# A change to a kernel

A Trainium2 kernel in Tile. Each change is traced through the code before it is run; then its result is given, and at the end why.

## The inputs

From the reference program:

~~~python
D_MODEL = 1024
BATCH = 1
SEQ = 256
DEPTH = 2
N_MIXERS = 2
N_POOL_LAYERS = (DEPTH + 1) // 2
N_MOBA_LAYERS = DEPTH // 2
POOL_WINDOWS = (2, 4, 8, 16)
N_POOL_GROUPS = len(POOL_WINDOWS)
POOL_GROUP = D_MODEL // N_POOL_GROUPS
HEAD_DIM = 64
N_HEADS = D_MODEL // HEAD_DIM
MOBA_BLOCK = 256
MOBA_TOPK = 3
Q_CHUNK = 128
NUM_BUCKETS = 32
MAX_DISTANCE = 1024
D_FF = 4 * D_MODEL
EPS = 1e-6
DEPTH_2 = 1
N_META = 16
GDN_HEADS = D_MODEL // 256
GDN_DK = 128
GDN_DV = 128
FOX_HEADS = D_MODEL // 128
FOX_DH = 64
D_MIX = GDN_HEADS * GDN_DV + FOX_HEADS * FOX_DH
CONV_K = 4
CHUNK = 64
BLOCK_Q = 128
D_FF_2 = -(-8 * D_MODEL // (3 * 256)) * 256
MASK_VALUE = -1e30
GDN_QKV = 2 * GDN_HEADS * GDN_DK + GDN_HEADS * GDN_DV
IN_SIZES = (GDN_HEADS * GDN_DK, GDN_HEADS * GDN_DK, GDN_HEADS * GDN_DV, GDN_HEADS * GDN_DV,
            GDN_HEADS, GDN_HEADS,
            FOX_HEADS * FOX_DH, FOX_HEADS * FOX_DH, FOX_HEADS * FOX_DH, FOX_HEADS)
D_IN = sum(IN_SIZES)
def setup_inputs(seed=0):
    out = dict(first_inputs(seed))
    for name, value in second_inputs(seed + 1).items():
        if name != "x":
            out[name + "_2"] = value
    return out
def setup_inputs(seed=0):
    import zlib
    import numpy as np
    out = dict(_drawn_inputs(seed))
    spreads = {}
    factors = {'norm_mix': 6.763,
     'norm_mlp': 3.533,
     'pool_scale': 3.283,
     'attn_norm_w_2': 3.532,
     'gdn_norm_w_2': 22.208,
     'ffn_norm_w_2': 12.621,
     'final_norm_w_2': 23.117,
     'fgate_b_2': 2.99}
    for name, (base, spread) in spreads.items():
        noise = np.random.default_rng([zlib.crc32(name.encode()), seed]).standard_normal(out[name].shape)
        drawn = base * np.exp(spread * noise) if base else spread * noise
        out[name] = __import__('jax').numpy.asarray(drawn.astype(out[name].dtype))
    for name, factor in factors.items():
        out[name] = (out[name] * factor).astype(out[name].dtype)
    return out
~~~

## The kernel

This version passes the check below. Parts that the changes do not touch are left out, as marked.

~~~python
import numpy as np
import concourse.bacc as bacc
import concourse.bass as bass
import concourse.tile as tile
from concourse import mybir
from concourse.bass_utils import run_bass_kernel_spmd
F32 = mybir.dt.float32
F32R = mybir.dt.float32r
I32 = mybir.dt.int32
AF = mybir.ActivationFunctionType
ALU = mybir.AluOpType
AX = mybir.AxisListType
P = 128
D = 1024
KT = D // P
S = 256
NMETA = 16
T2 = NMETA + S
DFF = 4096
DFF2 = 2816
EPS = 1e-6
NEG = -1e30
POOL_WINDOWS = (2, 4, 8, 16)
PADW = 16
NH = 16
GH = 4
FH = 8
PIECE = 1024
RSQRT_MAGIC = 1597463007.0
T5_STARTS = [0, 1, 2, 3, 4, 5, 6, 7, 8, 9, 10, 11, 12, 13, 14, 15, 16, 21, 27, 35, 46, 59, 77, 99, 128, 166, 216]
B_BAND = 0
B_EDGE = 4 * 128
B_PREV = B_EDGE + 4 * PADW
B_N = B_PREV + 4 * PADW
# ... lines 35 to 40 stand in the diff
M_TRIU = M_FMASK + T2
M_GT = M_TRIU + 128
M_N = M_GT + 128
def shape_constants():
    bd = np.zeros((P, B_N), np.float32)
    mk = np.zeros((P, M_N), np.float32)
    i = np.arange(P)
    mk[:, M_TRIU:M_TRIU + P] = i[:, None] <= i[None, :]
    mk[:, M_GT:M_GT + P] = i[:, None] > i[None, :]
    for n in range(7):
        m = 1 << n
        same = (i[:, None] // (2 * m)) == (i[None, :] // (2 * m))
# ... lines 53 to 69 left out
    return np.eye(P, dtype=np.float32), bd, mk, onehot
V_NMIX0, V_NMLP0, V_NMIX1, V_NMLP1, V_ATT, V_FFN, V_C = 0, 1, 2, 3, 4, 5, 6
# ... lines 72 to 89 left out
def interleave(main, filler, ratio=None):
    owed = 0.0
    for r in main:
        owed += r if ratio is None else ratio
# ... lines 94 to 98 left out
def build(tc, a, out, dbg=None):
    nc = tc.nc
    vec, act, pe, pool, sp = nc.vector, nc.scalar, nc.tensor, nc.gpsimd, nc.sync
    from contextlib import ExitStack
    ctx = ExitStack()
    with ctx:
# ... lines 105 to 108 left out
        work = ctx.enter_context(tc.tile_pool(name="work", bufs=2))
# ... lines 110 to 121 left out
        def raw_piece(src, name):
            cols = src.shape[1]
            r = wraw.tile([P, 2048], F32, tag="raw", name=name)
            sp.dma_start(r[:, :cols], src)
            return r
        fences = []
        def set_fences():
            traced = nc.cur_bb.bb.instructions
            fences[:] = [next(i for i in reversed(traced) if i.engine == e)
                         for e in (mybir.EngineType.DVE, mybir.EngineType.Activation)]
        def later():
            st = ExitStack()
            for f in fences:
                st.enter_context(tc.issue_after(f))
            return st
        class Chunk:
            def __init__(self, src, name, raw=None, spare=0, inmraw=0):
                self.src, self.name, self.spare, self.inmraw = src, name, spare, inmraw
                self.pieces = {}
                self.raw = {}
                if raw is not None:
                    sp.dma_start(raw[2], src)
                    self.raw[0] = raw[2]
            def piece(self, i):
                if i not in self.pieces:
                    self.piece_hi(i)
                    self.piece_lo(i)
                return self.pieces[i]
            def piece_hi(self, i):
                c0 = i // 2 * 2048
                if c0 not in self.raw:
                    n = min(2048, self.src.shape[1] - c0)
                    self.raw[c0] = raw_piece(self.src[:, c0:c0 + n], f"{self.name}_r{c0}")
                r = self.raw[c0][:, i % 2 * PIECE:(i % 2 + 1) * PIECE]
                if i < self.spare or i < self.inmraw:
                    if i < self.inmraw:
                        both = p1.tile([P, 2048], F32R, tag="mraw", name=f"{self.name}_m{i}", bufs=2)
                    else:
                        both = big_tile(f"{self.name}_p{i}", F32R)
                    hi, lo = both[:, :PIECE], both[:, PIECE:2 * PIECE]
                else:
                    hi = wsp.tile([P, PIECE], F32R, tag="whi", name=f"{self.name}_h{i}")
                    lo = wsp.tile([P, PIECE], F32R, tag="wlo", name=f"{self.name}_l{i}")
                self.pieces[i] = (hi, lo)
                with later():
                    act.activation(hi, r, AF.Copy)
            def piece_lo(self, i):
                hi, lo = self.pieces[i]
                r = self.raw[i // 2 * 2048][:, i % 2 * PIECE:(i % 2 + 1) * PIECE]
                with later():
                    vec.tensor_tensor(lo, r, hi.bitcast(F32), ALU.subtract)
# ... lines 173 to 176 left out
        def split_chunk(src, name, spare=0):
            return Chunk(src, name, spare=spare)
        def mm3(ps, l, r, first, last):
            pe.matmul(ps, l[0], r[0], start=first, stop=False)
            pe.matmul(ps, l[0], r[1], start=False, stop=False)
            pe.matmul(ps, l[1], r[0], start=False, stop=last)
        x = const.tile([P, 2, D], F32, name="x")
        vecs = const.tile([P, 15 * KT], F32, name="vecs")
# ... lines 185 to 192 left out
        def vcol(v):
            return vecs[:, v * KT:(v + 1) * KT]
        def rsqrt_col(v, n, name, rows=P):
            y = work.tile([P, n], F32, tag=f"rs_y{n}", name=f"{name}_y", bufs=4)
            h = work.tile([P, n], F32, tag=f"rs_h{n}", name=f"{name}_h", bufs=2)
            t = work.tile([P, n], F32, tag=f"rs_t{n}", name=f"{name}_t", bufs=2)
            y, h, t = y[:rows], h[:rows], t[:rows]
            vec.tensor_scalar(y.bitcast(I32), v.bitcast(I32), -0.5, RSQRT_MAGIC, ALU.mult, ALU.add)
            vec.tensor_scalar(h, v, -0.5, None, ALU.mult)
            for _ in range(3):
                if n == 1:
                    vec.scalar_tensor_tensor(t, y, y, h, ALU.mult, ALU.mult)
                else:
                    vec.tensor_tensor(t, y, y, ALU.mult)
                    vec.tensor_tensor(t, t, h, ALU.mult)
                vec.scalar_tensor_tensor(y, t, 1.5, y, ALU.add, ALU.mult)
            return y
        def square_sum(src, ss, n, name, rows=P):
            sq = work.tile([P, 512], F32, tag="sq", name=f"{name}_sq{n}", bufs=1)
            act.activation(sq[:rows], src, AF.Square, accum_out=ss[:rows, n:n + 1])
        def ss_tile(name):
            return work.tile([P, 2], F32, tag="ss", name=f"{name}_ss", bufs=4)
        def row_rstd(ss, name, rows=P):
            v = work.tile([P, 1], F32, tag="ssv", name=f"{name}_v", bufs=4)
            vec.tensor_scalar(v[:rows], ss[:rows, 0:1], ss[:rows, 1:2], D * EPS, ALU.add, ALU.add)
            return rsqrt_col(v[:rows], 1, name, rows)
        def normed(xs, ss, name, rows=P):
            y = row_rstd(ss, name, rows)
            xn = big_tile(f"{name}_xn")[:rows, :D]
# ... lines 222 to 225 left out
        def sums_of(xs, name, rows=P):
            ss = ss_tile(name)
            for n in range(2):
                square_sum(xs[:, n * 512:(n + 1) * 512], ss, n, name, rows)
            return ss
# ... lines 231 to 237 left out
        def pair_scaled(tp, scale, shift, kt, name, rows=P):
            hf = work.tile([P, T2], F32, tag="prob", name=f"{name}_hf{kt}", bufs=4)
            hf = hf[:, :2 * P].rearrange("p (k n) -> p k n", k=2)[:, :, :rows]
            for k in range(2):
                o, src = hf[:, k], tp[:, (kt + k) % 4 * P:(kt + k) % 4 * P + rows]
                col = slice(kt + k, kt + k + 1)
                if shift is None:
                    act.activation(o, src, AF.Copy, scale=scale[:, col])
                else:
                    act.activation(o, src, AF.Identity, bias=shift[:, col], scale=scale[:, col])
            return hf
        def pair_split(hf, hi, lo, c0, kt, rows=P):
# ... lines 250 to 256 left out
        def hl_tiles(name, n):
            hi = big_tile(f"{name}_hi", F32R)[:, :KT * n].rearrange("p (k n) -> p k n", k=KT)
            lo = big_tile(f"{name}_lo", F32R)[:, :KT * n].rearrange("p (k n) -> p k n", k=KT)
# ... lines 260 to 262 left out
        p1 = p1ctx.enter_context(tc.tile_pool(name="p1", bufs=1))
        def t2k(name, bufs=8):
            return p1.tile([P, 512], F32, tag="t2k", name=name, bufs=bufs)
        cact = const.tile([P, KT], F32, name="cact")
        act.activation(cact, vcol(V_C), AF.Silu)
        modcol = [const.tile([P, 4 * KT], F32, name=f"modcol{i}") for i in range(2)]
        gates = {}
        COL_OF = {0: 0, 1: 1, 3: 2, 4: 3}
        def gate_tile(i, j):
            if (i, j) not in gates:
                gates[i, j] = p1.tile([P, D], F32, tag="gate", name=f"gate{i}{j}", bufs=2)
            return gates[i, j]
        def col_bias(i, s, hf, tp):
            j = COL_OF[s] * KT + hf * 4
            b0 = (V_B + i * 4 + COL_OF[s]) * KT + hf * 4
            dst = modcol[i][:, j:j + 4]
            vec.tensor_tensor(dst, tp[:, :4], vecs[:, b0:b0 + 4], ALU.add)
            if s in (1, 4):
                nv = (V_NMIX0, V_NMLP0, V_NMIX1, V_NMLP1)[2 * i + (s == 4)] * KT + hf * 4
                vec.scalar_tensor_tensor(dst, dst, 1.0, vecs[:, nv:nv + 4], ALU.add, ALU.mult)
        def mod_units(i, s):
            units = []
            for hf in range(2):
                st = {}
                def unit(q, hf=hf, st=st):
                    r = p1.tile([P, 2048], F32, tag="mraw", name=f"wm{i}{s}{hf}{q}", bufs=2)
                    sp.dma_start(r, a["w_mod"][i, s, hf, q])
                    if q == 0:
                        st["ac"] = t2k(f"macc{i}{s}{hf}")
                    ac = st["ac"]
                    for k in range(4):
                        kt = 4 * q + k
                        w = r[:, k * 512:(k + 1) * 512]
                        if kt == 0:
                            vec.tensor_scalar(ac, w, cact[:, kt:kt + 1], None, ALU.mult)
                        else:
                            vec.scalar_tensor_tensor(ac, w, cact[:, kt:kt + 1], ac, ALU.mult, ALU.add)
# ... lines 300 to 302 left out
                    if s in COL_OF:
                        for k in range(4):
                            pe.matmul(tp[:, k:k + 1], ac[:, k * P:(k + 1) * P], ones[:, 0:1], start=True, stop=True)
                        col_bias(i, s, hf, tp)
                    else:
                        pe.matmul(tp, ones, ac, start=True, stop=True)
# ... lines 309 to 311 left out
                        vec.tensor_tensor(gate_tile(i, j)[:, hf * 512:(hf + 1) * 512], tp, brow, ALU.add)
                units += [lambda u=unit: u(0), lambda u=unit: u(1)]
            return units
        def add_to_x(ps, tok, n, gate, ss, name):
# ... lines 316 to 318 left out
            if gate is None:
                vec.tensor_tensor(xs, ps, xs, ALU.add)
            else:
                tmp = t2k(f"{name}_t")
                vec.tensor_tensor(tmp, ps, gate[:, n * 512:(n + 1) * 512], ALU.mult)
                vec.tensor_tensor(xs, tmp, xs, ALU.add)
            if ss is not None:
                square_sum(xs, ss, n, name)
        VA = {mybir.EngineType.DVE, mybir.EngineType.Activation}
        def boundary(ac, gate, scale, shift, h, c0, name, final=None, ahead=None):
            with tc.manual_schedule(engines=VA | {mybir.EngineType.PE} if ahead else VA):
                ss = [ss_tile(f"{name}{t}") for t in range(2)]
                sq = [ss_tile(f"{name}q{t}") for t in range(2)] if final is not None else ss
                src = [x[:, t] for t in range(2)]
                if final is not None:
                    src = [big_tile(f"{name}_q{t}")[:, :D] for t in range(2)]
                xn = [big_tile(f"{name}_xn{t}")[:, :D] for t in range(2)]
                tps = [None, None]
                ys = {}
                def add(t, n):
                    c = slice(n * 512, (n + 1) * 512)
                    add_to_x(ac[t, n], t, n, gate, None, f"{name}{t}{n}")
                    if final is not None:
                        vec.tensor_tensor(src[t][:, c], x[:, t, c], final[:, c], ALU.mult)
                def squares(t, n):
                    c = slice(n * 512, (n + 1) * 512)
                    square_sum(x[:, t, c], ss[t], n, f"{name}{t}")
                    if final is not None:
                        square_sum(src[t][:, c], sq[t], n, f"{name}q{t}")
                def normalize(t):
                    y = row_rstd(ss[t], f"{name}{t}")
                    if final is not None:
                        v = work.tile([P, 1], F32, tag="ssw", name=f"{name}w{t}", bufs=4)
                        vec.tensor_scalar(v, sq[t][:, 0:1], sq[t][:, 1:2], 1024.0, ALU.add, ALU.mult)
                        vec.tensor_scalar(v, v, y, y, ALU.mult, ALU.mult)
                        vec.tensor_scalar(v, v, D * EPS, None, ALU.add)
                        y2 = rsqrt_col(v, 1, f"{name}z{t}")
                        vec.tensor_scalar(y, y, 32.0, None, ALU.mult)
                        ys[t] = y
                        vec.tensor_scalar(y2, y2, y, None, ALU.mult)
                        y = y2
                    z = work.tile([P, 1], F32, tag="y32", name=f"{name}y32{t}", bufs=4)
                    vec.tensor_scalar(z, y, 32.0, None, ALU.mult)
                    vec.tensor_scalar(xn[t][:, :512], src[t][:, :512], z, None, ALU.mult)
                    act.activation(xn[t][:, 512:], src[t][:, 512:], AF.Copy, scale=z)
                    tps[t] = [tp_tile(f"{name}_tp{t}{g}") for g in range(2)]
                    for kt in range(KT):
                        pe.transpose(tps[t][kt // 4][:, kt % 4 * P:(kt % 4 + 1) * P], xn[t][:, kt * P:(kt + 1) * P], ident)
                def scaled(t, kt):
                    return pair_scaled(tps[t][kt // 4], scale, shift, kt, f"{name}{t}")
                def split(hf, t, kt):
                    pair_split(hf, *h, c0 + t * P, kt)
# ... lines 371 to 382 stand in the diff
                    products(8)
                    w.piece_lo(2)
                    split(scaled(0, 0), 0, 0)
                    split(scaled(0, 2), 0, 2)
                    hf = scaled(0, 4)
                    hf2 = scaled(0, 6)
                    w.piece_hi(3)
                    add(1, 0)
                    squares(1, 0)
                    split(hf, 0, 4)
                    split(hf2, 0, 6)
                    add(1, 1)
                    squares(1, 1)
                    w.piece_lo(3)
                    normalize(1)
                    for kt in range(0, KT, 2):
                        split(scaled(1, kt), 1, kt)
                    set_fences()
                    return h
                normalize(0)
                add(1, 0)
                squares(1, 0)
                add(1, 1)
                hf = scaled(0, 0)
                squares(1, 1)
                split(hf, 0, 0)
                split(scaled(0, 2), 0, 2)
                hf = scaled(0, 4)
                hf2 = scaled(0, 6)
                normalize(1)
                split(hf, 0, 4)
                split(hf2, 0, 6)
                for kt in range(0, KT, 2):
                    split(scaled(1, kt), 1, kt)
            set_fences()
            if final is not None:
                with later():
                    for t in range(2):
                        vec.tensor_scalar(x[:, t], src[t], ys[t], None, ALU.mult)
            return h
        inorder = tc.manual_schedule(engines={mybir.EngineType.SP, mybir.EngineType.DVE, mybir.EngineType.Activation,
                                              mybir.EngineType.Pool})
        inorder.__enter__()
        rows0 = big_tile("rows0")
        pool.memset(rows0[:2, :D], 1.0)
        sp.dma_start(rows0[:1, :2 * D], a["rows0"][:, :2 * D])
        rows1 = big_tile("rows1")
        sp.dma_start(rows1[:1, :2 * D], a["rows0"][:, 2 * D:4 * D])
        rows2 = big_tile("rows2")
        sp.dma_start(rows2[:1, :D], a["rows0"][:, 4 * D:])
        bands = big_tile("bands")[:, :B_N]
        sp.dma_start(bands, a["bands"])
        cbc = t2k("cbc")[:, :2 * P].rearrange("p (k n) -> p k n", k=2)
        halves = [slice(hf * 512, (hf + 1) * 512) for hf in range(2)]
        def first_tiles(where, name):
            if where == "split":
# ... lines 439 to 442 left out
        class FirstHalf:
            def __init__(self, s, hf, where):
                self.s, self.hf = s, hf
                self.ac = t2k(f"macc0{s}{hf}")
                self.ws = []
                for q in range(2):
                    rr = first_tiles(where[q], f"wm0{s}{hf}{q}")
                    src = a["w_mod"][0, s, hf, q]
                    if where[q] == "split":
                        for g in range(2):
                            sp.dma_start(rr[g], src[:, g * PIECE:(g + 1) * PIECE])
                    else:
                        sp.dma_start(rr[2], src)
                    self.ws += [rr[k // 2][:, k % 2 * 512:(k % 2 + 1) * 512] for k in range(4)]
            def products(self, shared=True):
                ac, ws = self.ac, self.ws
                if not shared:
                    vec.tensor_scalar(ac, ws[0], cact[:, 0:1], None, ALU.mult)
                    for kt in range(1, 3):
                        vec.scalar_tensor_tensor(ac, ws[kt], cact[:, kt:kt + 1], ac, ALU.mult, ALU.add)
                    return
                act.activation(ac, ws[0], AF.Copy, scale=cact[:, 0:1])
                for kt in range(1, 3):
                    pr = t2k(f"mpr0{self.s}{self.hf}{kt}")
                    act.activation(pr, ws[kt], AF.Copy, scale=cact[:, kt:kt + 1])
                    pool.tensor_tensor(ac, ac, pr, ALU.add)
            def sums(self):
                for kt in range(3, KT - 2):
                    vec.scalar_tensor_tensor(self.ac, self.ws[kt], cact[:, kt:kt + 1], self.ac, ALU.mult, ALU.add)
            def rows(self, tp):
                n, src = {0: (1, rows1[:, :D]), 1: (2, rows0[:, :D]), 2: (1, rows1[:, D:2 * D])}[self.s]
                pe.matmul(tp, ones[:n], src[:n, halves[self.hf]], start=True, stop=False)
                for kt in range(KT - 2, KT):
                    pe.matmul(tp, cbc[:, kt - KT + 2], self.ws[kt], start=False, stop=False)
                pe.matmul(tp, ones, self.ac, start=False, stop=True)
            def cols(self, tp):
                for k in range(4):
                    c = slice(k * P, (k + 1) * P)
                    for kt in range(KT - 2, KT):
                        pe.matmul(tp[:, k:k + 1], self.ws[kt][:, c], cact[:, kt:kt + 1], start=kt == KT - 2, stop=False)
                    pe.matmul(tp[:, k:k + 1], self.ac[:, c], ones[:, 0:1], start=False, stop=True)
        def pair_rstd(ss, name):
            v = work.tile([P, 2], F32, tag="ssv2", name=f"{name}_v", bufs=2)
            for t in range(2):
                vec.tensor_scalar(v[:, t:t + 1], ss[t][:, 0:1], ss[t][:, 1:2], D * EPS, ALU.add, ALU.add)
            y = rsqrt_col(v, 2, name)
# ... lines 489 to 491 left out
        for hf in range(2):
            nwp.append(mm_tile(f"nw{hf}"))
            pe.matmul(nwp[hf], ones[:1], rows0[:1, D + hf * 512:D + (hf + 1) * 512], start=True, stop=True)
        ss = [sums_of(x[:, t], f"n0{t}") for t in range(2)]
        for k in range(2):
            act.activation(cbc[:, k], ones, AF.Copy, scale=cact[:, KT - 2 + k:KT - 1 + k])
        y = pair_rstd(ss, "n0")
        h0 = [big_tile(f"h0{t}")[:, :D] for t in range(2)]
        for hf, c in enumerate(halves):
# ... lines 501 to 503 left out
        def apply():
            s, c, tp = late.pop(0)
            for t in range(2):
                vec.tensor_tensor(h0[t][:, c], h0[t][:, c], tp, ALU.mult if s else ALU.add)
        def one(s, hf, where):
            half = FirstHalf(s, hf, where)
            half.products()
# ... lines 511 to 545 left out
        one(0, 0, ("raw", "split"))
        apply()
        wp = Chunk(a["w_pool"], "wpool", first_tiles("mraw", "wpool"))
        one(1, 1, ("split", "split"))
        apply()
        wp.piece(0)
        one(0, 1, ("split", "split"))
# ... lines 553 to 556 left out
        for hf, c in enumerate(halves):
# ... lines 558 to 563 left out
        g1[0].products()
# ... lines 565 to 569 left out
        g1[1].products()
# ... lines 571 to 573 left out
        sc2 = FirstHalf(4, 0, ("split", "split"))
        sh2 = FirstHalf(3, 0, ("split", "split"))
        sc2.products()
        ss = [ss_tile(f"pool{t}") for t in range(2)]
        for hf, c in enumerate(halves):
            if hf:
# ... lines 580 to 582 left out
                sh2.products()
            vec.tensor_tensor(gate_tile(0, 0)[:, c], gate_tile(0, 0)[:, c], g1p[hf], ALU.mult)
            for t in range(2):
                add_to_x(accs[t, hf], t, hf, gates[0, 0], ss[t], f"pool{t}{hf}")
# ... lines 587 to 589 left out
        y = pair_rstd(ss, "mlp0n")
        sc2b = FirstHalf(4, 1, ("split", "mraw"))
        sh2b = FirstHalf(3, 1, ("mraw", "raw"))
        wu0 = Chunk(a["w_up_0"][0], "wu00")
        sc2b.products()
        xn0 = []
        for t in range(2):
            xn = big_tile(f"mlp0_xn{t}")[:, :D]
# ... lines 598 to 600 left out
            for kt in range(KT):
# ... lines 602 to 607 left out
        sh2b.products(False)
# ... lines 609 to 612 left out
        mod0 = (modcol[0][:, 3 * KT:4 * KT], modcol[0][:, 2 * KT:3 * KT])
# ... lines 614 to 622 left out
        set_fences()
        pending = mod_units(0, 5) + [u for s in (1, 0, 2, 4, 3, 5) for u in mod_units(1, s)]
        def ride(left):
            if len(pending) > left:
                with later():
# ... lines 628 to 630 left out
        def ws_steps(w, h, ft, ps, c0=0, n=S):
            for kt in range(KT):
                mm3(ps, w(ft * PIECE + kt * P, P), hl(h, kt, slice(c0, c0 + n)), kt == 0, kt == KT - 1)
                if kt % 4 == 3:
                    yield
        def weights_stationary(w, h, ft, ps, c0=0, n=S):
            for _ in ws_steps(w, h, ft, ps, c0, n):
                pass
        def tm_steps(w, h, tok0, m, ps):
            for kt in range(KT):
                mm3(ps, hl(h, kt, slice(tok0, tok0 + m)), w(kt * 512, 512), kt == 0, kt == KT - 1)
                if kt % 2:
                    yield
        def token_major(w, h, tok0, m, ps):
            for _ in tm_steps(w, h, tok0, m, ps):
                pass
# ... lines 647 to 653 stand in the diff
                c = k * D + n * 512
                mm3(ac[t, n], aT(j, k, t), w(c, 512), j == 0 and k == 0, j == nchunk - 1 and k == kk - 1)
            for j in range(nchunk):
                w, kk = chunk(j)
                if j < nchunk - 1:
                    for k in range(kk):
                        for t in range(2):
                            for n in range(2):
                                one(j, w, k, t, n, kk)
                            yield j
                else:
                    for k in range(kk):
# ... lines 666 to 676 stand in the diff
                try:
                    next(gen)
                except StopIteration as e:
                    return e.value
        def prefetch(w, n=4):
            def go():
                for i in range(n):
                    w.piece(i)
            return go
        def mlp(i, h, w0, wn, at):
            def act2(src, name):
                r = t2k(f"{name}r")
                act.activation(r, src, AF.Relu)
                sq = t2k(f"{name}q")
                act.activation(sq, r, AF.Square)
                return sq
            def a_tile(j):
                return big_tile(f"a{i}{j}", F32R)[:, :2048].rearrange("p (h k n) -> p h k n", h=2, k=4)
            def up_first():
                w = w0
                ab = a_tile(0)
                for t in range(2):
                    ps = mm_tile(f"up{i}0{t}")
                    token_major(w, h, t * P, P, ps)
                    sq = act2(ps, f"up{i}0{t}")
                    tp = tp_tile(f"upt{i}{t}")
                    for k in range(4):
                        pe.transpose(tp[:, k * P:(k + 1) * P], sq[:, k * P:(k + 1) * P], ident)
# ... lines 705 to 708 left out
            def up(j):
                w = w0 if j == 0 else split_chunk(a[f"w_up_{i}"][j - i], f"wu{i}{j}")
                ab = a_tile(j)
                for pr in range(2):
# ... lines 713 to 717 left out
                    sq = act2(ps, f"up{i}{j}{pr}")
                    ks = slice(2 * pr, 2 * pr + 2)
                    h_ap = ab[:, 0, ks].rearrange("p k n -> p (k n)")
                    l_ap = ab[:, 1, ks].rearrange("p k n -> p (k n)")
                    vec.tensor_copy(h_ap, sq)
                    vec.tensor_tensor(l_ap, sq, h_ap.bitcast(F32), ALU.subtract)
                return ab
            acts = {0: up_first() if i else up(0)}
            def chunk(j):
                at(j)
                if j < 7:
                    acts[j + 1] = up(j + 1)
# ... lines 730 to 736 stand in the diff
            nm = work.tile([P, 1], F32, tag="pnmax", name=f"{name}_nm", bufs=4)
            sm = work.tile([P, 1], F32, tag="psum", name=f"{name}_s", bufs=4)
            rs = work.tile([P, 1], F32, tag="prs", name=f"{name}_rs", bufs=4)
            vec.tensor_tensor_reduce(out=p, in0=ps, in1=bias, scale=1.0, scalar=-3e38, op0=ALU.add, op1=ALU.max,
                                     accum_out=m)
            vec.tensor_scalar(nm, m, -1.0, None, ALU.mult)
            act.activation(p, p, AF.Exp, bias=nm, accum_out=sm)
            vec.reciprocal(rs, sm)
            vec.tensor_scalar(p, p, rs, None, ALU.mult)
            return p
        toep = dram.tile([NH, 384], F32, name="toep")
# ... lines 748 to 758 left out
        def attention(i, h, w0, wn):
            vt = big_tile("att_v")[:, :2 * D].rearrange("p (t d) -> p t d", t=2)
            qT = big_tile("att_q")[:, :KT * S].rearrange("p (k n) -> p k n", k=KT)
            kT = big_tile("att_k")[:, :KT * S].rearrange("p (k n) -> p k n", k=KT)
            ohl = hl_tiles("att_o", S)
            toep_ap = toep[:, :]
            def values(n):
                w = split_chunk(a["w_v"][n], f"wv{n}") if n else w0
                for t in range(2):
                    ps = mm_tile(f"v{n}{t}")
                    yield from tm_steps(w, h, t * P, P, ps)
                    act.activation(vt[:, t, n * 512:(n + 1) * 512], ps, AF.Copy)
                    ride(4)
            def project(half):
                for which, dst, sc in ((0, qT, 0.125), (1, kT, 1.0)):
                    w = split_chunk(a["w_qk"][2 * which + half], f"wqk{which}{half}")
                    for pr in range(2):
                        ps = mm_tile(f"qk{which}{half}{pr}")
                        for q in range(2):
                            yield from ws_steps(w, h, 2 * pr + q, ps[:, q * S:(q + 1) * S])
# ... lines 779 to 837 left out
            def filler():
                yield from values(1)
                yield from project(1)
# ... lines 841 to 843 left out
            def wo(j, t):
# ... lines 845 to 847 left out
                for n in range(2):
                    if j == 0:
                        wops[t, n] = acc_tile(f"wo{t}{n}")
                    for k in range(4):
                        mm3(wops[t, n], hl(ohl, 4 * j + k, ts), wos[j](k * D + n * 512, 512), j == 0 and k == 0,
# ... lines 853 to 856 left out
            wn.piece(0)
            wn.piece(1)
            for _ in wo(1, 0):
                pass
            last = next(i for i in reversed(nc.cur_bb.bb.instructions) if i.engine == mybir.EngineType.PE)
            def rest():
                for j in range(2):
                    steps = wo(j, 1)
                    while True:
                        with tc.issue_after(last):
# ... lines 867 to 871 left out
            return wops, rest()
# ... lines 873 to 879 left out
        def mods(i, which):
            return [modcol[i][:, c * KT:(c + 1) * KT] for c in (2 * which + 1, 2 * which)]
        wv0 = split_chunk(a["w_v"][0], "wv0")
        ac = mlp(0, mlp0_h, wu0, wv0, lambda j: None)
        h = boundary(ac, lambda: gates[0, 1], *mods(1, 0), hl_tiles("att1", S), 0, "att1")
        wu1 = Chunk(a["w_up0"], "wu10", inmraw=2)
        ac, rest = attention(1, h, wv0, wu1)
        while len(pending) > 4:
            ride(4)
        h = boundary(ac, lambda: gates[1, 0], *mods(1, 1), hl_tiles("mlp1", S), 0, "mlp1", ahead=(rest, wu1))
        def wide_row(src, name):
            row = big_tile(name)[:, :D]
            sp.dma_start(row, src.partition_broadcast(P))
            return row
        early = {}
        def meta(j):
            if j == 5:
                early["nf"] = wide_row(a["norm_final"], "nf")
                early["u"] = hl_tiles("u", T2)
                xm = big_tile("xm")[:NMETA, :D]
                sp.dma_start(xm, a["meta"])
# ... lines 901 to 911 stand in the diff
        sp.dma_start(masks, a["masks"])
        triu = masks[:, M_TRIU:M_TRIU + P]
        gt = masks[:, M_GT:M_GT + P]
        def t4(tag, name, bufs=1):
            return p2.tile([P, GH, P], F32, tag=tag, name=name, bufs=bufs)
        def row272(name):
            return work.tile([P, T2], F32, tag="prob", name=name, bufs=4)
        CH = [(0, NMETA), (NMETA, P), (NMETA + P, P)]
        qk = big_tile("gqk").rearrange("p (h n) -> p h n", h=8)
        vz = big_tile("gv")
        gq, gk = qk[:, 0:4], qk[:, 4:8]
# ... lines 923 to 926 left out
        fvm = zb[:NMETA, 1024:1536]
        act.activation(fvm, fvp, AF.Copy)
        for t in range(2):
            ps = mm_tile(f"fv{t}")
            token_major(wfv, u, NMETA + t * P, P, ps)
            act.activation(fv[:, t], ps, AF.Copy)
        wsr = row272("wsr")[:, :KT * 16]
        wsh = p2.tile([P, KT * 16], F32R, name="wsh")
        wsl = p2.tile([P, KT * 16], F32R, name="wsl")
# ... lines 936 to 941 left out
        for kt in range(KT):
            ks = slice(kt * 16, kt * 16 + 16)
            mm3(ps[:16, :T2], (wsh[:, ks], wsl[:, ks]), (uhi[:, kt], ulo[:, kt]), kt == 0, kt == KT - 1)
# ... lines 945 to 954 left out
        def gate_chain():
# ... lines 956 to 963 left out
            for i, n in ((slice(0, 1), NMETA), (slice(1, 3), P)):
                bias = grow[:n, 0:12].unsqueeze(1).broadcast_to([n, i.stop - i.start, 12])
                vec.tensor_tensor(zz[:n, i], tp[:n, i, 4:16], bias, ALU.add)
# ... lines 967 to 975 left out
            vec.scalar_tensor_tensor(zz, zz, 0.0, lg, ALU.max, ALU.add)
            vec.tensor_scalar(beta, beta, 1.0, None, ALU.add)
            vec.reciprocal(beta, beta)
# ... lines 979 to 993 left out
        def conv_proj(chunk, dst, ci):
            w = split_chunk(a["w_in"][ci], f"wi{chunk}")
            for h in range(4):
                ps = mm_tile(f"cp{chunk}{h}")[:, :T2]
                yield from ws_steps(w, u, h, ps, 0, T2)
                cw = convw[:, ci * 4 + h]
                cb = p2.tile([P, T2 + 4], F32, tag="conv_b", name=f"cb{chunk}{h}", bufs=2)
# ... lines 1001 to 1004 left out
                for j in range(3):
                    vec.scalar_tensor_tensor(y, cb[:, j:j + T2], cw[:, j:j + 1], y, ALU.mult, ALU.add)
            act.activation(dst, dst, AF.Silu)
            yield
        hold = [big_tile(f"hold{i}")[:, :2048].rearrange("p (s h n) -> p s h n", s=4, h=GH) for i in range(2)]
# ... lines 1010 to 1025 left out
        def tmp(name, i=None, tag="tmp", bufs=6):
            if i == 0:
                return p2.tile([P, GH, NMETA], F32, tag=f"{tag}0", name=name, bufs=min(bufs, 4))
# ... lines 1029 to 1052 left out
        def gdn_keys(i):
# ... lines 1054 to 1059 left out
            for h in range(GH):
                sq = work.tile([P, 512], F32, tag="sq", name=f"{nm}sq{h}", bufs=1)
                act.activation(sq[:c, :P], ktp[:c, h * P:(h + 1) * P], AF.Square,
                               accum_out=ssk[:c, i * GH + h:i * GH + h + 1])
            if i < 2:
                kd = st["kd"] = hold[0][:, i]
                vec.tensor_tensor(kd[:c], ps3(ktp, c, P), st["dec"][:c, :, c - 1:c].broadcast_to([c, GH, P]), ALU.mult)
            yield
        def gdn_norms():
            vec.tensor_scalar(ssk, ssk, EPS, None, ALU.add)
            rk = rsqrt_col(ssk, 3 * GH, "grk")
# ... lines 1071 to 1079 left out
        def gdn_system(i):
# ... lines 1081 to 1087 left out
            at = st["at"] = hold[1][:, i - 1] if i else tmp(f"{nm}at", 0, "at", 1)
# ... lines 1089 to 1092 left out
        def gdn_inverse(i):
# ... lines 1094 to 1102 left out
            N = st["N"] = hold[1][:, 1 + i] if i else tmp(f"{nm}N", 0, "N", 1)
# ... lines 1104 to 1106 left out
            while (1 << n) < c:
# ... lines 1108 to 1116 left out
                for up, dn in blocks:
# ... lines 1118 to 1126 left out
                for up, dn in blocks:
                    for h in range(GH):
                        pe.matmul(xps[dn, h], am[up, h, dn], T[up, h, :w], start=True, stop=True)
                    act.activation(X[dn, :, :w], xps[dn], AF.Copy)
                yield
                yps = ps3(acc_tile(f"{nm}Y{n}"), c, w)
                for up, dn in blocks:
                    for h in range(GH):
                        pe.matmul(yps[up, h], X[dn, h, :w], N[dn, h, dn], start=True, stop=True)
                    vec.tensor_tensor(N[up, :, dn], N[up, :, dn], yps[up], ALU.subtract)
                yield
                n += 1
        def gdn_values(i):
# ... lines 1140 to 1146 left out
            vs = st["vs"] = t4("vs", f"{nm}vs", 2) if i else hold[0][:, 2]
            vec.tensor_tensor(vs[:c], ps3(vtp, c, P), bh(st["sk"][:c], c), ALU.mult)
            yield
            if i:
# ... lines 1151 to 1163 left out
                vec.tensor_scalar(vq, sqp[:, 0:GH], EPS, EPS * P * P, ALU.add, ALU.mult)
                yield
        def gdn_state(i):
# ... lines 1167 to 1172 left out
            if real:
# ... lines 1174 to 1176 left out
                for h in range(GH):
                    vec.scalar_tensor_tensor(x0[:, h], kS[:, h * P:(h + 1) * P], eg[:, 8 + h:9 + h], x0[:, h],
                                             ALU.mult, ALU.add)
# ... lines 1180 to 1191 left out
            if i < 2:
# ... lines 1193 to 1195 left out
                if real:
                    for h in range(GH):
                        vec.scalar_tensor_tensor(S0[:, h], S0[:, h], eg[:, h:h + 1], sps[:, h * P:(h + 1) * P],
                                                 ALU.mult, ALU.add)
                else:
                    state[0] = hold[0][:, 3]
                    vec.tensor_copy(state[0].rearrange("p h n -> p (h n)"), sps)
                yield
        def gdn_out(i):
# ... lines 1205 to 1212 left out
            vec.tensor_tensor(o1, ps3(ops, P, P), o1, ALU.add)
# ... lines 1214 to 1216 left out
            for h in range(GH):
                sq = work.tile([P, 512], F32, tag="sq", name=f"{nm}so{h}", bufs=1)
                act.activation(sq[:, :P], o[:, h], AF.Square, accum_out=ms[:, h:h + 1])
            vv = small("vv")
            vec.tensor_tensor(vv, st["vv"], ms, ALU.add)
            ro = rsqrt_col(vv, GH, f"{nm}ro")
# ... lines 1223 to 1234 left out
        def delta_gate():
# ... lines 1236 to 1238 left out
            for t in range(2):
                ps = mm_tile(f"z{t}")
                yield from tm_steps(w, u, NMETA + t * P, P, ps)
# ... lines 1242 to 1244 left out
        def fox_qk():
            pool.memset(qa[64:66], 1.0)
            pool.memset(ka[64:66], 1.0)
            sp.dma_start(qa[65:66], fcd[0:1][:, :, NMETA:])
            sp.dma_start(ka[64:65], fcd[1:2])
            for ci, dst, c0, n, sc in ((3, qa, NMETA, S, 0.125), (4, ka, 0, T2, 1.0)):
                w = split_chunk(a["w_in"][ci], f"wi{ci}")
                for ft in range(4):
                    ps = mm_tile(f"fqk{ci}{ft}")[:, :n]
                    yield from ws_steps(w, u, ft, ps, c0, n)
                    for e in range(2):
                        act.activation(dst[:64, 2 * ft + e], ps[64 * e:64 * e + 64], AF.Copy, scale=sc)
        def fox_heads():
            st = {}
            def scores(h):
                ps = mm_tile(f"fs{h}")
                offs = (0, NMETA + P)
                for t in range(2):
                    n = NMETA + P * (t + 1)
# ... lines 1264 to 1266 left out
                for t in range(2):
                    n = NMETA + P * (t + 1)
                    st[h].append(softmax_rows(ps[:, offs[t]:offs[t] + n], masks[:, M_FMASK + T2 - n:M_FMASK + T2], n,
                                              f"fm{h}{t}"))
            def transposes(h):
# ... lines 1272 to 1276 left out
                for t in range(2):
                    pe.transpose(tp[:, t * P:(t + 1) * P], pp[t][:, NMETA:NMETA + P], ident)
                for t in range(2):
                    pe.transpose(tp[:NMETA, S + t * P:S + (t + 1) * P], pp[t][:, :NMETA], ident)
                bt = po[:, S + e * P:S + (e + 1) * P]
                pe.transpose(bt, pp[1][:, NMETA + P:], ident)
                pt = p2.tile([P, 3 * P], F32, tag="pT", name=f"fpT{h}", bufs=2)
                pm = p2.tile([P, S], F32, tag="pm", name=f"fpM{h}", bufs=2)[:NMETA]
                act.activation(pt[:, :S], tp[:, :S], AF.Copy)
                act.activation(pt[:, S:S + P], bt, AF.Copy)
                vec.tensor_copy(pm, tp[:NMETA, S:])
# ... lines 1288 to 1318 left out
        def early_gates():
            yield from gate_chain()
# ... lines 1321 to 1327 left out
        def gdn():
            for i in range(3):
                yield from paced(gdn_keys(i), R_PREP)
            yield from paced(gdn_norms(), R_PREP)
            for i in range(3):
                yield from paced(gdn_system(i), R_PREP)
            def rest():
                while "conv" not in done:
                    yield
                for i in range(3):
                    yield from gdn_values(i)
                yield from gdn_state(0)
            yield from paced(alternate(*(gdn_inverse(i) for i in range(3)), rest()), R_INV)
            yield from paced(gdn_state(1), R_ST)
            yield from until("z")
            yield from paced(alternate(gdn_state(2), gdn_out(1)), R_ST)
            yield from paced(gdn_out(2), R_ST)
        def mixed(j, k, t):
            src = out_tile(("ofox", "ogdn")[j])
            return src[:, 0, k, t * P:(t + 1) * P], src[:, 1, k, t * P:(t + 1) * P]
        wg0 = split_chunk(a["w_gu0"], "wgu0")
        wo = rows_steps(2, lambda j: (split_chunk(a["w_out"][1 - j], f"wout{j}", spare=3 * j), 4), mixed, "wout",
                        prefetch(wg0), (tp_tile, mm_tile))
        def fox():
            yield from conv_proj(2, gv, 2)
            yield from conv_proj(0, gq, 0)
            done.add("conv")
            yield from fox_qk()
            def z():
                yield from delta_gate()
# ... lines 1358 to 1363 left out
        ac = drain(wo)
        fh = boundary(ac, None, vcol(V_FFN), None, hl_tiles("f", S), 0, "f")
        NJ = DFF2 // 256
# ... lines 1367 to 1401 left out
        ac = drain(rows_steps(NJ, fchunk, lambda j, k, t: (facts[j][:, 0, k, t * P:(t + 1) * P],
                                                           facts[j][:, 1, k, t * P:(t + 1) * P]), "fd", None))
        ss = [ss_tile(f"fd{t}") for t in range(2)]
# ... lines 1405 to 1490 left out
~~~

## The check

Each version is built for the chip and then run in the instruction-level simulator with its race detector on. The run must end, and the outputs must be finite and agree with the reference within bounds. A version can fail by a data race, a semaphore race, a deadlock, NaN or inf, wrong values, a read of memory that it has not written, or a refusal by the build. The simulator fills memory that was never written with NaN and refuses most reads of bytes that still belong to an earlier tile. Tile gives a tile its slot at its first write; tiles of one tag take their slots in the order in which the code first writes them, while other ready work may be reordered; a deadlock over slots is found when the kernel is built.

## Change 1, to the kernel above

~~~diff
--- before.py
+++ after.py
@@ -35,6 +35,7 @@
 R_GATE = 1.0
 R_WO = 0.4
 R_HOLD = 5
+R_HOLDU = 6
 R_PREP, R_INV, R_ST = 0.9,0.6,2.0
 M_LVL = 0
 M_FMASK = 7 * 128
@@ -371,12 +372,33 @@
                 def products(n):
                     for _ in range(n):
                         next(ahead[0], None)
+                def order_u():
+                    for kt in range(0, KT, 2):
+                        split(scaled(0, kt), 0, kt)
+                    for n in range(2):
+                        add(1, n)
+                        squares(1, n)
+                    normalize(1)
+                    for kt in range(0, KT, 2):
+                        split(scaled(1, kt), 1, kt)
+                    set_fences()
+                    with later():
+                        for t in range(2):
+                            vec.tensor_scalar(x[:, t], src[t], ys[t], None, ALU.mult)
                 add(0, 0)
                 squares(0, 0)
                 add(0, 1)
                 squares(0, 1)
                 if ahead:
                     w = ahead[1]
+                    if final is not None:
+                        products(R_HOLDU)
+                        w.piece_hi(3)
+                        normalize(0)
+                        products(8)
+                        w.piece_lo(3)
+                        order_u()
+                        return h
                     products(R_HOLD)
                     w.piece_hi(2)
                     normalize(0)
@@ -647,7 +669,7 @@
         def split_to(dst_hi, dst_lo, src):
             act.activation(dst_hi, src, AF.Copy)
             vec.tensor_tensor(dst_lo, src, dst_hi.bitcast(F32), ALU.subtract)
-        def rows_steps(nchunk, chunk, aT, name, before_last, tiles=None):
+        def rows_steps(nchunk, chunk, aT, name, before_last, tiles=None, hold=False):
             tiles = tiles or (acc_tile, acc_tile)
             ac = {(t, n): tiles[t](f"{name}{t}{n}") for t in range(2) for n in range(2)}
             def one(j, w, k, t, n, kk):
@@ -666,11 +688,16 @@
                         w.piece(k)
                     if before_last:
                         before_last()
-                    for t in range(2):
+                    def last(t):
                         for n in range(2):
                             for k in range(kk):
                                 one(j, w, k, t, n, kk)
-                        yield j
+                                if k % 2:
+                                    yield j
+                    yield from last(0)
+                    if hold:
+                        return ac, last(1)
+                    yield from last(1)
             return ac
         def drain(gen):
             while True:
@@ -730,7 +757,7 @@
                 return split_chunk(a["w_down"][i, j], f"wd{i}{j}", spare=(4, 2)[i] if j == 7 else 0), 4
             return drain(rows_steps(8, chunk, lambda j, k, t: (acts[j][:, 0, k, t * P:(t + 1) * P],
                                                                acts[j][:, 1, k, t * P:(t + 1) * P]),
-                                    f"dn{i}", prefetch(wn)))
+                                    f"dn{i}", prefetch(wn, (4, 3)[i]), hold=i > 0))
         def softmax_rows(ps, bias, n, name):
             p = work.tile([P, T2], F32, tag="prob", name=f"{name}_p", bufs=4)[:, :n]
             m = work.tile([P, 1], F32, tag="pmax", name=f"{name}_m", bufs=4)
@@ -901,11 +928,13 @@
                 transposed_h(normed(xm, sums_of(xm, "um", NMETA), "um", NMETA), vcol(V_ATT), None, *early["u"], 0, "um",
                              NMETA)
         wfv = split_chunk(a["w_zv"][1], "wfv")
-        ac = mlp(1, h, wu1, wfv, meta)
+        ac, rest = mlp(1, h, wu1, wfv, meta)
         u = uhi, ulo = early["u"]
         fvp = mm_tile("fvm")[:NMETA]
-        token_major(wfv, u, 0, NMETA, fvp)
-        boundary(ac, lambda: gates[1, 1], vcol(V_ATT), None, u, NMETA, "u", early["nf"])
+        def ahead():
+            yield from rest
+            yield from tm_steps(wfv, u, 0, NMETA, fvp)
+        boundary(ac, lambda: gates[1, 1], vcol(V_ATT), None, u, NMETA, "u", early["nf"], ahead=(ahead(), wfv))
         p1ctx.close()
         p2 = ctx.enter_context(tc.tile_pool(name="p2", bufs=1, reuse_waits="tile"))
         masks = p2.tile([P, M_N], F32, name="masks")
~~~

### Trace

**Step 1. The diff, hunk by hunk.**
- `R_HOLDU = 6`: a trace-time count.
- `boundary`: adds `order_u()` and a branch taken when both `ahead` and `final` are set. It touches `ac` in PSUM, `x`, `src`, `xn`, `tps`, and piece 3 of `w` (tags `whi`/`wlo`).
- `rows_steps`: the last chunk becomes a generator `last(t)` yielding every second `k`. With `hold` it returns `(ac, last(1))`.
- `mlp`: prefetch of `wn` is 4 pieces for `i=0`, 3 for `i=1`; `hold=i > 0`.
- Call site: `mlp(1, ...)` is unpacked into `ac, rest`. A generator `ahead()` runs `rest`, then `tm_steps(wfv, u, 0, NMETA, fvp)`, replacing `token_major`. `boundary` receives `(ahead(), wfv)`.

**Step 2. Return values.**
`drain` returns `e.value`. For `i=0`, `hold` is false, so `ac` alone comes back and `ac = mlp(0, ...)` matches. For `i=1` the pair comes back and is unpacked as such. The `wout` and `fd` calls leave `hold` at False and keep receiving `ac`. `last(1)` is an unstarted generator; its closure holds `j=7`, `w` and `kk=4`, and nothing rebinds them after the return. The flags stay right: `stop` at `j == nchunk - 1 and k == kk - 1` is reached for t=1 once `rest` has run. This closes.

**Step 3. Does `add(1, n)` read PSUM before the held group ends?**
`last(1)` has n=0,1 and k=0..3, and yields at k=1 and k=3, so it has 4 yields. `products(6)` calls `next` six times:
- calls 1 to 4 trace all 8 `mm3` of `last(1)`;
- call 5 finishes `last(1)` and traces kt=0,1 of `tm_steps`, yielding at kt=1;
- call 6 traces kt=2,3.

`add(1, n)` sits in `order_u`, traced afterwards. Its DVE reads of `ac[1, n]` therefore have their producers already traced, and Tile inserts those waits. The Trainium skill's PSUM page demands this ordering by bank and quadrant; the trace order supplies it here. t=0 is complete before `mlp` returns, since `yield from last(0)` precedes the `return`. No fault here.

**Step 4. Who writes each piece of `wfv` before `tm_steps` reads it?**
`tm_steps` asks for `w(kt * 512, 512)`. With `PIECE = 1024`, kt=0,1 lie in piece 0, kt=2,3 in piece 1, kt=4,5 in piece 2 (columns 2048 to 3071) and kt=6,7 in piece 3 (3072 to 4095). `prefetch(wn, (4, 3)[i])` with `i=1` runs `w.piece(0)`, `w.piece(1)` and `w.piece(2)`; each performs `piece_hi` and `piece_lo`. Pieces 0 to 2 are whole before `boundary`. Piece 3 is left to the new branch.

The branch, in trace order, is:
- `products(R_HOLDU)`: ends after kt=3, as counted above;
- `w.piece_hi(3)`: allocates `hi` and `lo`, stores `self.pieces[i] = (hi, lo)`, and writes only `hi` through `act.activation(hi, r, AF.Copy)`;
- `normalize(0)`: eight PE transposes into `tps[0]`;
- `products(8)`: call 7 traces kt=4,5, and call 8 traces kt=6,7. The remaining six calls find the generator exhausted, and `next(ahead[0], None)` returns None;
- `w.piece_lo(3)`: only now is `vec.tensor_tensor(lo, r, hi.bitcast(F32), ALU.subtract)` traced.

So for kt=6 and 7, `mm3` is traced before the write of piece 3's `lo`.

**Step 5. Could the accessor still make `lo` in time?**
The accessor behind `w(c, n)` stands in left-out lines. The printed `piece(i)` creates both halves only under `if i not in self.pieces`. After `piece_hi(3)` the key 3 is present, so `piece(3)` would return the pair as stored, with `lo` untouched. `piece_lo` is printed as called only from `piece` and from `boundary`. Nothing printed fills `lo` earlier.

**Step 6. Is that `lo` read by an instruction?**
`mm3(ps, l, r, ...)` contains `pe.matmul(ps, l[0], r[1], start=False, stop=False)`, where `r` is `w(kt*512, 512)` and `r[1]` is the `lo` half. At kt=6 it reads columns 0 to 511 of `lo`, at kt=7 columns 512 to 1023, 128 partitions each. `wfv` comes from `split_chunk(a["w_zv"][1], "wfv")` with `spare=0` and `inmraw=0`, so `lo` is a fresh `wsp` tile of tag `wlo`. Before `piece_lo` it has no write at all.

**Step 7. Can the schedule rescue the order?**
Tile derives dependencies from the order of accesses. A matmul traced before the write has no producer for `lo`; the later DVE write is instead ordered after that read. The block also runs under `manual_schedule` with PE among the engines when `ahead` is set. The write therefore cannot move in front of the matmul. The slot is given at the first write, so the read meets a tile not yet placed, or bytes belonging to an earlier `wlo` tile. Every schedule has this.

**Step 8. Does the older `ahead` use show the same order harmlessly?**
In the `mlp1` boundary, `products(8)` also precedes `w.piece_lo(2)`. There `ahead[0]` is attention's `rest()`, which steps `wo(j, 1)` with weights `wos[j]`, while `w` is `wu1`. Those products never touch `w`. In the new call the generator consumes the very chunk whose `lo` is pending, so the resemblance does not cover it.

**Step 9. The remaining places.**
`order_u` splits `scaled(0, kt)` for kt=0,2,4,6 after `normalize(0)` has set `tps[0]`, and t=1 after `normalize(1)`. `ys[0]` and `ys[1]` are set in `normalize` because `final` is given. The closing `tensor_scalar(x[:, t], src[t], ys[t], ...)` equals the older tail, and `return h` prevents a second copy. Raw columns 2048 onward for piece 3 were loaded by prefetch of piece 2, since both have `i // 2 * 2048 = 2048`. The meta columns of `u` are written at j=5, before `tm_steps`. Nothing else stands out.

**Step 10. Weighing.**
One fault is certain on every schedule: the kt=6 and kt=7 matmuls for `fvp` read piece 3's `lo` before anything writes it. The expected first sign is a refused read of unwritten or foreign bytes. A build that stops over the tile with no slot, or a slot cycle between that matmul and the write, is the lesser possibility. NaN reaching `fvp` would come only later. The forecast is a failure by reading memory not yet written.

Verdict before the run: it reads memory that it has not written, or goes out of bounds (chance of passing: 4 in 100).

### Result

The version read memory that it had not written, or went out of bounds.

~~~text
RuntimeError: Attempt to read data for sbuf tensor wfv_l3_5754 (id: 945) accessed memory that's potentially conflicting with
  - wd17_l2_5643 (line 165, 
~~~

## Trying a fix

Steps 4 to 7 found it: `wfv_l3_5754` is piece 3's `lo`. The `wd17_l2_5643` entry names the earlier `wlo` tile, allocated on line 165 (`lo = wsp.tile`), before the message is cut. The repair must put `piece_lo(3)` before the product calls reaching kt=6.

~~~diff
--- before.py
+++ after.py
@@ -396,6 +396,6 @@
                         w.piece_hi(3)
                         normalize(0)
+                        w.piece_lo(3)
                         products(8)
-                        w.piece_lo(3)
                         order_u()
                         return h
~~~

`lo` is now written before calls 7 and 8, so kt=6 and 7 get a producer. The new risk is a cycle: the PE waits for the vector write, which needs a slot last held by `wd17`. Those held matmuls end within the first six calls, and `normalize(0)` needs none of the later products. No tile is added. A second fault behind the refused read, in the longer-held group, is the remaining doubt. Chance of passing: 88 in 100.

The patched version passed the check.

The run confirms that piece 3's `lo` is now written before it is read; the patched version was not run on a chip. The patch cures the fault. Only the trace order of `piece_lo(3)` against `products(8)` changes, so the engines keep their own orders and the only added wait is that of the kt=6 and 7 products on the write. The held group, the three-piece prefetch and `order_u` all stay, and the printed code shows no other place to mend.

## Why change 1 failed

The deciding rule is that a tile must be written in trace order before a matmul reads it; it comes from the code, the check's statement and the message. Before the change, `prefetch(wn)` wrote all four pieces, both halves of each, before `token_major` was traced. A chip would be harmed too: the matmul could take another weight's residual, since nothing orders it after the write. The size of that error is not run.

The trace in hindsight. The forecast was right, with the right cause, and the patched version bears it out. Steps 4 and 6 decided it. Step 5 rested on the left-out accessor behind `w(c, n)`; the result settles that it does not fill `lo`. Step 7 left open an unplaced tile or an earlier `wlo` tile's bytes; the message shows the latter. Step 8's account of `wos[j]` rests partly on left-out lines. The build raised neither a tile without a slot nor a slot cycle before the read. The patched version showed no second fault.

To carry over. When a weight's split into high and low parts is moved among generator-driven matmuls, count the yields and check that each part's write is traced before the first matmul that reads it, especially when the generator consumes that same chunk.
